# A change to a kernel

A Trainium2 kernel in Tile. Each change is traced through the code before it is run; then its result is given, and at the end why.

## The reference

~~~python
import math
import jax, jax.numpy as jnp
from jax import lax
import numpy as np
D_MODEL = 2048
BATCH = 1
SEQ = 512
DEPTH = 1
DEC_BATCH = 1
DEC_SEQ = 64
PAST_LEN = 512
CHUNK = 64
N_HEADS = 8
HEAD_DIM = 128
ATTN_W = N_HEADS * HEAD_DIM
CONV_GROUPS = 8
CONV_CH = D_MODEL - ATTN_W
CONV_WIDTH = 3
IN_COLS = 3 * ATTN_W + 3 * CONV_CH
D_FF = ((8 * D_MODEL + 3 * 256 - 1) // (3 * 256)) * 256
QBLOCK = 128
EPS = 1e-6
kernel_name = "stick_breaking_shortconv_hybrid_stream_step"
def rmsnorm(x, g):
    xf = x.astype(jnp.float32)
    y = xf * lax.rsqrt(jnp.mean(xf * xf, axis=-1, keepdims=True) + EPS) * g.astype(jnp.float32)
    return y.astype(x.dtype)
def stick_breaking(q, k, v, q_pos, k_pos):
    z = jnp.einsum('bqhd,bkhd->bhqk', q.astype(jnp.float32), k.astype(jnp.float32)) / math.sqrt(HEAD_DIM)
    mask = (k_pos[None, :] < q_pos[:, None])[None, None]
    log_1mb = jnp.where(mask, jax.nn.log_sigmoid(-z), 0.0)
    after = lax.cumsum(log_1mb, axis=3, reverse=True) - log_1mb
    w = jnp.where(mask, jnp.exp(jax.nn.log_sigmoid(z) + after), 0.0)
    return jnp.einsum('bhqk,bkhd->bqhd', w.astype(v.dtype), v)
def stick_breaking_blocks(q, k, v, q_offset):
    B, T, H, Dh = q.shape
    k_pos = jnp.arange(k.shape[1])
    if T <= QBLOCK:
        return stick_breaking(q, k, v, q_offset + jnp.arange(T), k_pos)
    nb = T // QBLOCK
    qb = q.reshape(B, nb, QBLOCK, H, Dh).transpose(1, 0, 2, 3, 4)
    starts = q_offset + jnp.arange(nb) * QBLOCK
    out = lax.map(lambda a: stick_breaking(a[0], k, v, a[1] + jnp.arange(QBLOCK), k_pos), (qb, starts))
    return out.transpose(1, 0, 2, 3, 4).reshape(B, T, H, Dh)
def hybrid_layer(x, k_past, v_past, conv_past, g_norm1, w_in, g_q, g_k, conv_w,
                 g_attn_out, g_conv_out, w_out, g_norm2, w_gate, w_up, w_down):
    B, T, _ = x.shape
    P = k_past.shape[1]
    hn = rmsnorm(x, g_norm1)
    proj = hn @ w_in
    q, k, v, gb, gc, hc = jnp.split(proj, [ATTN_W, 2 * ATTN_W, 3 * ATTN_W,
                                           3 * ATTN_W + CONV_CH, 3 * ATTN_W + 2 * CONV_CH], axis=-1)
    q = rmsnorm(q.reshape(B, T, N_HEADS, HEAD_DIM), g_q)
    k = rmsnorm(k.reshape(B, T, N_HEADS, HEAD_DIM), g_k)
    v = v.reshape(B, T, N_HEADS, HEAD_DIM)
    k_all = jnp.concatenate([k_past.astype(k.dtype), k], axis=1)
    v_all = jnp.concatenate([v_past.astype(v.dtype), v], axis=1)
    o_attn = stick_breaking_blocks(q, k_all, v_all, P).reshape(B, T, ATTN_W)
    u = gc * hc
    padded = jnp.concatenate([conv_past.astype(u.dtype), u], axis=1)
    conv = (conv_w[0] * padded[:, 0:T] + conv_w[1] * padded[:, 1:T + 1]
            + conv_w[2] * padded[:, 2:T + 2])
    o_conv = gb * conv
    new_conv = padded[:, -(CONV_WIDTH - 1):]
    mix = jnp.concatenate([rmsnorm(o_attn, g_attn_out), rmsnorm(o_conv, g_conv_out)], axis=-1)
    x = x + mix @ w_out
    h2 = rmsnorm(x, g_norm2)
    x = x + (jax.nn.silu(h2 @ w_gate) * (h2 @ w_up)) @ w_down
    return x, k, v, new_conv
def setup_inputs(seed: int = 0) -> dict:
    key = jax.random.key(seed)
    ks = jax.random.split(key, 20)
    f32 = jnp.float32
    nrm = lambda k, shape, s: jax.random.normal(k, shape, f32) * s
    return {
        "x_prompt": nrm(ks[0], (BATCH, SEQ, D_MODEL), 1.0),
        "x_sample": nrm(ks[1], (DEC_BATCH, DEC_SEQ, D_MODEL), 1.0),
        "cache_k": nrm(ks[2], (DEPTH, DEC_BATCH, PAST_LEN, N_HEADS, HEAD_DIM), 1.0),
        "cache_v": nrm(ks[3], (DEPTH, DEC_BATCH, PAST_LEN, N_HEADS, HEAD_DIM), 1.0),
        "state_conv": nrm(ks[4], (DEPTH, DEC_BATCH, CONV_WIDTH - 1, CONV_CH), 1.0),
        "g_norm1": 1.0 + nrm(ks[5], (DEPTH, D_MODEL), 0.01),
        "w_in": nrm(ks[6], (DEPTH, D_MODEL, IN_COLS), D_MODEL ** -0.5),
        "g_q": 1.0 + nrm(ks[7], (DEPTH, HEAD_DIM), 0.01),
        "g_k": 1.0 + nrm(ks[8], (DEPTH, HEAD_DIM), 0.01),
        "conv_w": nrm(ks[9], (DEPTH, CONV_WIDTH, CONV_CH), CONV_WIDTH ** -0.5),
        "g_attn_out": 1.0 + nrm(ks[10], (DEPTH, ATTN_W), 0.01),
        "g_conv_out": 1.0 + nrm(ks[11], (DEPTH, CONV_CH), 0.01),
        "w_out": nrm(ks[12], (DEPTH, D_MODEL, D_MODEL), D_MODEL ** -0.5),
        "g_norm2": 1.0 + nrm(ks[13], (DEPTH, D_MODEL), 0.01),
        "w_gate": nrm(ks[14], (DEPTH, D_MODEL, D_FF), D_MODEL ** -0.5),
        "w_up": nrm(ks[15], (DEPTH, D_MODEL, D_FF), D_MODEL ** -0.5),
        "w_down": nrm(ks[16], (DEPTH, D_FF, D_MODEL), D_FF ** -0.5),
    }
def reference(x_prompt, x_sample, cache_k, cache_v, state_conv, g_norm1, w_in, g_q, g_k,
              conv_w, g_attn_out, g_conv_out, w_out, g_norm2, w_gate, w_up, w_down):
    yp, ys = x_prompt, x_sample
    kp_l, vp_l, cp_l, ks_l, vs_l, cs_l = [], [], [], [], [], []
    for l in range(DEPTH):
        wts = (g_norm1[l], w_in[l], g_q[l], g_k[l], conv_w[l], g_attn_out[l], g_conv_out[l],
               w_out[l], g_norm2[l], w_gate[l], w_up[l], w_down[l])
        kp0 = jnp.zeros((yp.shape[0], 0, N_HEADS, HEAD_DIM), yp.dtype)
        cp0 = jnp.zeros((yp.shape[0], CONV_WIDTH - 1, CONV_CH), yp.dtype)
        yp, kp, vp, cp = hybrid_layer(yp, kp0, kp0, cp0, *wts)
        ys, kn, vn, cn = hybrid_layer(ys, cache_k[l], cache_v[l], state_conv[l], *wts)
        kp_l.append(kp); vp_l.append(vp); cp_l.append(cp)
        ks_l.append(kn); vs_l.append(vn); cs_l.append(cn)
    k_prompt = jnp.stack(kp_l); v_prompt = jnp.stack(vp_l); conv_prompt = jnp.stack(cp_l)
    k_sample = jnp.stack(ks_l); v_sample = jnp.stack(vs_l); conv_sample = jnp.stack(cs_l)
    return (yp, ys, k_prompt, v_prompt, conv_prompt, k_sample, v_sample, conv_sample)
_drawn_inputs = setup_inputs
def setup_inputs(seed=0):
    import zlib
    import numpy as np
    out = dict(_drawn_inputs(seed))
    spreads = {}
    factors = {'g_norm1': 3.739,
     'g_q': 8.0,
     'g_k': 5.404,
     'g_attn_out': 47.129,
     'g_conv_out': 43.536,
     'g_norm2': 31.593,
     'state_conv': 3.977}
    for name, (base, spread) in spreads.items():
        noise = np.random.default_rng([zlib.crc32(name.encode()), seed]).standard_normal(out[name].shape)
        drawn = base * np.exp(spread * noise) if base else spread * noise
        out[name] = __import__('jax').numpy.asarray(drawn.astype(out[name].dtype))
    for name, factor in factors.items():
        out[name] = (out[name] * factor).astype(out[name].dtype)
    return out
~~~

## The kernel

This version passes the check below. Parts that the changes do not touch are left out, as marked.

~~~python
import heapq
import math
from contextlib import ExitStack
import concourse.bass as bass
import concourse.tile as tile
from concourse import mybir
from concourse.masks import make_identity
from concourse._compat import with_exitstack
F32 = mybir.dt.float32
F32R = mybir.dt.float32r
AF = mybir.ActivationFunctionType
ALU = mybir.AluOpType
PSUM = bass.MemoryType.PSUM
P = 128
TP = 512
TS = 64
T = TP + TS
HALF = T // 2
HALVES = ((0, HALF), (HALF, T))
D = 2048
KD = D // P
# ... lines 22 to 26 left out
NFF = FF // P
# ... lines 28 to 31 left out
NP = KD // 2
NFP = NFF // 2
# ... lines 34 to 48 left out
NA = len(HEADS_A)
def down_calls():
# ... lines 51 to 56 left out
    assert gone == NFP
    return calls
class Pipeline:
    def __init__(self):
        self.now, self.seq, self.heap = 0, 0, []
    def spawn(self, gen, delay=0):
        self.seq += 1
        heapq.heappush(self.heap, (self.now + delay, self.seq, gen))
    def run_due(self):
        while self.heap and self.heap[0][0] <= self.now:
            gen = heapq.heappop(self.heap)[2]
            try:
                self.spawn(gen, next(gen))
            except StopIteration:
                pass
    def tick(self):
        self.now += 1
        self.run_due()
    def flush(self):
        while self.heap:
            self.now = max(self.now, self.heap[0][0])
            self.run_due()
@with_exitstack
def tile_hybrid_stream_step(
# ... lines 81 to 83 left out
    g_attn_out, g_conv_out, w_out, g_norm2, w_gate, w_up, w_down,
    y_prompt, y_sample, k_prompt, v_prompt, conv_prompt, k_sample, v_sample, conv_sample,
):
    nc = tc.nc
    mm = nc.tensor.matmul
    xp, xs = x_prompt[0], x_sample[0]
    ck, cv = cache_k[0, 0], cache_v[0, 0]
    w_in, w_out, w_gate, w_up, w_down = w_in[0], w_out[0], w_gate[0], w_up[0], w_down[0]
# ... lines 92 to 95 left out
    const = ctx.enter_context(tc.tile_pool(name="const", bufs=1, side="left"))
    wpool = ctx.enter_context(tc.tile_pool(name="wpool", bufs=2, side="left"))
    rpool = ctx.enter_context(tc.tile_pool(name="rpool", bufs=1, side="left"))
    tmp = tc.alloc_tile_pool(name="tmpa", bufs=2, side="left")
    rpad = ctx.enter_context(tc.tile_pool(name="rpad", bufs=1, side="right"))
    rpad.tile([P, 56], F32, name="rpad_t")
    ypool = tc.alloc_tile_pool(name="ypool", bufs=1, reuse_waits="tile", side="right")
    tpool = tc.alloc_tile_pool(name="tpool", bufs=1, reuse_waits="tile", side="right")
    xpool = tc.alloc_tile_pool(name="xpool", bufs=1, side="right")
    lpool = tc.alloc_tile_pool(name="lpool", bufs=1, reuse_waits="tile", side="left")
    xt_dram = tc.dram_tile([KD, P, T], F32, name="xt_dram")
    x2_dram = tc.dram_tile([KD, P, T], F32, name="x2_dram")
    hid_dram = tc.dram_tile([NFP, 2 * FORMS, P, HALF], F32, name="hid_dram")
    qk_dram = tc.dram_tile([NH, 2, P, T], F32, name="qk_dram")
    v_dram = tc.dram_tile([NH, P, 5, P], F32, name="v_dram")
    mixc_dram = tc.dram_tile([NG, P, 2, T], F32, name="mixc_dram")
    ps_pj = ctx.enter_context(tc.tile_pool(name="ps_pj", bufs=3, space=PSUM))
    ps_z = tc.alloc_tile_pool(name="ps_z", bufs=1, space=PSUM)
    def misc(name):
        return ps_z.tile([P, 512], F32, tag="misc", name=name, bufs=2)
    specs = []
    for half in (1, 0):
# ... lines 118 to 128 stand in the diff
    NU = len(gu)
    UNITS.update(enumerate(gu))
    first_block = len(specs)
    ready = []
    raw_tile = {"A": wpool.tile([P, 2, 2048], F32, tag="raw", name="raw_a", bufs=1)}
    def weight_raw(i):
        src, nk, ncol = specs[i]
        raw = raw_tile["A"][:, i % 2, : nk * ncol]
        return raw, raw.rearrange("p (k c) -> p k c", k=nk), src
    def weight_split(i):
        nk, ncol = specs[i][1:]
        hi = wpool.tile([P, 2048], F32R, tag="whi", name=f"whi{i}")[:, : nk * ncol]
        lo = wpool.tile([P, 2048], F32R, tag="wlo", name=f"wlo{i}")[:, : nk * ncol]
        ready.append((hi.rearrange("p (k c) -> p k c", k=nk), lo.rearrange("p (k c) -> p k c", k=nk)))
        return hi, lo
    def weight_parts(raw, hi, lo, a, b, lo_eng):
        nc.scalar.copy(out=hi[:, a:b], in_=raw[:, a:b])
        lo_eng.tensor_tensor(out=lo[:, a:b], in0=raw[:, a:b], in1=hi[:, a:b].bitcast(F32), op=ALU.subtract)
    raws = {}
    def load_weight():
        i = len(raws)
        raws[i], raw3, src = weight_raw(i)
        nc.sync.dma_start(out=raw3, in_=src)
    def split_weight(lo_eng):
        raw = raws[len(ready)]
        n = specs[len(ready)][1] * specs[len(ready)][2]
        hi, lo = weight_split(len(ready))
        for a in range(0, n, 1024):
            weight_parts(raw, hi, lo, a, a + 1024, lo_eng)
    pos = [0]
    def next_weight():
        i = pos[0]
        pos[0] += 1
        end = first_block
        while len(raws) < min(i + 2, end):
            load_weight()
        while len(ready) < min(i + 2, end):
            split_weight(nc.vector)
        while len(raws) < min(i + 3, end):
            load_weight()
        out = ready[i]
        ready[i] = None
        return out
    pipe = Pipeline()
    def product(ps, whi, wlo, csl, frame, nk, a, b):
        for k in range(nk):
            xhi, xlo = frame(k)
            for n, (w_, x_) in enumerate(((whi, xhi), (wlo, xhi), (whi, xlo))):
                mm(ps, w_[:, k, csl], x_[:, a:b], start=(k == 0 and n == 0), stop=(k == nk - 1 and n == 2))
            pipe.tick()
    def split(hi, lo, src, lo_eng=None):
        nc.scalar.copy(out=hi, in_=src)
        (lo_eng or nc.vector).tensor_tensor(out=lo, in0=src, in1=hi.bitcast(F32), op=ALU.subtract)
    def parts(name, bufs=2):
        t = tmp.tile([P, 2, HALF], F32R, tag="hl", name=name, bufs=bufs)
# ... lines 184 to 209 left out
    def col(name, i=0):
        return vec[:, rows[name] + i : rows[name] + i + 1]
    def rsqrt_mean(dst, src, n, width):
        ms = tmp.tile([P, HALF], F32, tag="ms", name="ms", bufs=1)[:, :width]
# ... lines 214 to 223 left out
        mm(ps, oner, src_hi, start=True, stop=False)
        mm(ps, oner, src_lo, start=False, stop=True)
# ... lines 226 to 228 left out
    wanted = [(-NA, 0), (1 - NA, 0), (-NA, 1), (1 - NA, 1)] + [(n, c) for n in range(2 - NA, 0) for c in range(2)]
# ... lines 230 to 237 left out
    hold = []
    def source(n, c):
        kind, i, a, m = UNITS[n]
# ... lines 241 to 248 left out
    def load_columns(gone=(), one=False):
        free.extend(gone)
        while wanted and room(*wanted[0]) and (one or not hold):
            n, c = wanted.pop(0)
            one = False
            src, wide_, m = source(n, c)
            halves = room(n, c)
            for h in halves:
                free.remove(h)
            t = raw_tile[halves[0][0]]
            t = t[:, halves[0][1], :] if len(halves) == 1 else t.rearrange("p h e -> p (h e)")
            t = t[:, : 2 * m * wide_]
            nc.sync.dma_start(out=t.rearrange("p (k e) -> p k e", e=wide_), in_=src)
            if c is None:
                v = t.rearrange("p (j s h c) -> p j s h c", s=2, h=2, c=P)
                region[n, 0], region[n, 1] = (v[:, :, :, 0, :], halves), (v[:, :, :, 1, :], ())
            else:
                region[n, c] = t.rearrange("p (j s c) -> p j s c", s=2, c=P), halves
# ... lines 267 to 269 left out
    spool = [lpool]
    def weight_sums(n):
        st, m, tt = unit[n], UNITS[n][3], nc.vector.tensor_tensor
        st["a21"], st["a22"] = (region[n, 1][0][:, :, q, :] for q in range(2))
        st["s1"] = spool[0].tile([P, NP, P], F32, tag="s1", name="s1")[:, :m]
# ... lines 275 to 283 left out
    def prepare(n, p_):
        st = unit.setdefault(n, {"summed": -1, "split": set()})
        m = UNITS[n][3]
        if p_ == 1:
            st["a11"], st["a12"] = (region[n, 0][0][:, :, q, :] for q in range(2))
        if p_ == 6:
            while st["summed"] not in (6, 3):
                one_sum(n)
        if p_ == 3:
            while st["summed"] != 3:
                one_sum(n)
        src = {1: "a11", 2: "a12", 3: "a12", 4: "a22", 5: "s1", 6: "a11", 7: "a21"}[p_]
        slot_turn[0] += 1
        whl = wpool.tile([P, 2, NP, P], F32R, tag=("whi", "wlo")[slot_turn[0] % 2], name="whl")[:, :, :m]
        split(whl[:, 0], whl[:, 1], st[src])
        operand[n, p_] = whl
        st["split"].add(p_)
        if n >= NGU:
            if p_ == 1:
                summing.append(n)
            if summing and p_ != 2:
                k = summing[0]
                if unit[k]["summed"] != 6 or p_ == 6:
                    one_sum(k)
                if unit[k]["summed"] == 3:
                    summing.pop(0)
            if p_ in (3, 4):
                st["gone"] = st.get("gone", 0) + 1
                if st["gone"] == 2:
                    load_columns(region.pop((n, 0))[1])
            return
        for c, need in enumerate(({1, 2, 6, 3}, {5, 7, 4})):
            if p_ in need and need <= st["split"]:
                load_columns(region.pop((n, c))[1])
    def one_sum(n):
        st = unit[n]
        if "sums" not in st:
            st["sums"] = weight_sums(n)
        st["summed"] = next(st["sums"]) or 0
    def multiply(ps, n, p_, start):
        whl, xs_ = operand.pop((n, p_)), frames(n, p_)
        for j, (xh, xl) in enumerate(xs_):
            for q, (w_, x_) in enumerate(((0, xh), (1, xh), (0, xl))):
                mm(ps, whl[:, w_, j, :], x_, start=(start and j == 0 and q == 0),
                   stop=(j == len(xs_) - 1 and q == 2), skip_group_check=True)
            pipe.tick()
    def frames(n, p_):
        kind, _, a, m = UNITS[n]
        if n < 0:
            return [a_frame(p_, j) for j in range(NP)]
        if kind == "down":
            return [(slots[a + j][p_ - 1][:, 0, :], slots[a + j][p_ - 1][:, 1, :]) for j in range(m)]
        if p_ < 3:
            return h2a[p_ - 1 :: 2]
        if p_ == 3:
            return b22s
        return [(frame_sum(p_, j, 0), frame_sum(p_, j, 1)) for j in range(m)]
    def run(n, p_, early=False):
        st = unit[n]
        kind, fp = UNITS[n][:2]
        def kept(tag):
            t = tmp.tile([P, HALF], F32, tag=tag, name="part", bufs=1)
            nc.scalar.copy(out=t, in_=st["y"])
            return t
        def done(c, i, ps, part=None):
            if n < 0:
                a_finish(n, c, i, ps, part)
            elif kind != "down":
                finish(kind, fp, c, i, ps, part)
            elif n in last:
                store_y(n, c, i)
        def add(c, i, ps, part=None):
            if kind != "down":
                return
            if n in first:
                if part is not None:
                    nc.vector.tensor_tensor(out=acc[fp, c, i], in0=ps, in1=part, op=ALU.add)
                else:
                    nc.scalar.copy(out=acc[fp, c, i], in_=ps)
                return
            if ps is not None:
                nc.vector.tensor_tensor(out=acc[fp, c, i], in0=ps, in1=acc[fp, c, i], op=ALU.add)
            if part is not None:
                nc.gpsimd.tensor_tensor(out=acc[fp, c, i], in0=acc[fp, c, i], in1=part, op=ALU.add)
        if kind == "down" and p_ == 1 and n in first:
            take_blocks(fp)
        later = kind == "down" and n not in first
        if p_ == 1:
            st["y"] = ps_pj.tile([P, HALF], F32, tag="pj", name="psy")
# ... lines 373 to 379 stand in the diff
        elif p_ == 6:
            multiply(st["y"], n, 6, False)
            st["u2"] = kept("ms" if n == NGU - 1 else "t")
            if later:
                add(1, 0, None, st["u2"])
        elif p_ == 7:
            st["w"] = ps_z.tile([P, 512], F32, tag=f"z{n % 2 + 1}", name="psw")[:, :HALF]
            multiply(st["w"], n, 7, True)
            if later:
                add(1, 1, st["w"])
            if "u4" in st:
                done(1, 1, st["w"], st["u4"])
        elif p_ == 5:
            multiply(st["y"], n, 5, False)
            st["u4"] = kept("acc")
            if early:
# ... lines 396 to 399 left out
        elif p_ == 3 and early:
            st["v"] = ps_pj.tile([P, HALF], F32, tag="pj", name="psv")
            multiply(st["v"], n, 3, True)
        elif p_ == 3:
# ... lines 404 to 411 left out
    b11 = xpool.tile([P, NP, 2, HALF], F32R, name="b11")
    bod = xpool.tile([P, NP, 2, 2, HALF], F32R, name="bod")
    b12a = lpool.tile([P, NP - 1, 2, HALF], F32R, tag="rb", name="b12a")
    b12b = lpool.tile([P, 2, HALF], F32R, tag="s1", name="b12b")
    vecs = lpool.tile([P, T + 4], F32, tag="u", name="vecs")
    vraw, g1raw = vecs[:, :P], vecs[:KD, P : 2 * P]
# ... lines 418 to 420 left out
    def a_frame(p_, j):
        if p_ == 1:
            t = b11[:, j]
        elif p_ in (2, 3):
            t = bod[:, j, p_ - 2]
        elif p_ in (5, 6):
# ... lines 427 to 431 left out
    XCH = ((0, 1), (1, 2)) + tuple((k, k + 2) for k in range(2, KD, 2))
# ... lines 433 to 441 left out
        t = tmp.tile([P, 2, HALF], F32, tag="hl", name="xsn", bufs=3).rearrange("p i t -> p (i t)")
# ... lines 443 to 477 left out
    def x_sums(j, tag):
        st = stp[j]
        ev, od = st[:, 0], st[:, 1]
        ge, go = g1c[:, 2 * j : 2 * j + 1], g1c[:, 2 * j + 1 : 2 * j + 2]
        b11s = tmp.tile([P, HALF], F32, tag="ms", name="b11s", bufs=1)
        b22s = tmp.tile([P, HALF], F32, tag="t", name="b22s", bufs=1)
        nc.scalar.activation(out=b11s, in_=ev[:, :HALF], func=AF.Copy, scale=ge)
        nc.scalar.activation(out=b22s, in_=od[:, HALF:], func=AF.Copy, scale=go)
        ta, tb = (tmp.tile([P, 2, HALF], F32, tag=tag, name="tab", bufs=3 if tag == "hl" else 2) for _ in range(2))
        t1, t2, t3, t4 = ta[:, 0], ta[:, 1], tb[:, 0], tb[:, 1]
# ... lines 488 to 491 left out
        two = t12a[j] = tpool.tile([P, 2, 2, HALF], F32R, tag=f"t{j}", name=f"t12a_{j}")
# ... lines 493 to 506 left out
    def e_tile(name):
        return tmp.tile([P, 2, HALF], F32, tag="e", name=name).rearrange("p i t -> p (i t)")
    def hl_tile(name):
        return tmp.tile([P, 2, HALF], F32, tag="hl", name=name, bufs=3).rearrange("p i t -> p (i t)")
    LAG = 3
    with tc.manual_schedule(engines={mybir.EngineType.Activation, mybir.EngineType.DVE, mybir.EngineType.SP}):
        wv = {}
        def raw0(q):
            return raw_tile["A"][:, q // 2, q % 2 * 1024 : (q % 2 + 1) * 1024]
# ... lines 516 to 519 left out
        def split_wv(v, q):
            if q % 2 == 0:
                wv[v, q // 2] = [wpool.tile([P, 2048], F32R, tag=tag, name=tag) for tag in ("whi", "wlo")]
            hi, lo = (t[:, q % 2 * 1024 : (q % 2 + 1) * 1024] for t in wv[v, q // 2])
# ... lines 524 to 546 left out
        v0ps = [[ps_pj.tile([P, HALF], F32, tag="pj", name="pj") if (c, i) != (1, 1) else
                 ps_z.tile([P, 512], F32, tag="z2", name="pjz")[:, :HALF] for i in range(2)] for c in range(2)]
# ... lines 549 to 562 left out
        for kt in range(KD + LAG):
# ... lines 564 to 596 left out
        v1ps = [[ps_z.tile([P, 512], F32, tag=f"z{i}", name="pjz")[:, :HALF] for i in range(2)],
                [ps_pj.tile([P, HALF], F32, tag="pj", name="pj") for i in range(2)]]
        load_columns([("A", 0)])
        for kt in range(KD):
# ... lines 601 to 622 left out
        R1 = rpool.tile([P, T], F32, tag="R", name="R1", bufs=2)
# ... lines 624 to 630 left out
    def tokens(E, dst, dst_s, dram, lag):
# ... lines 632 to 635 left out
        ta = hl_tile("tok")[:, :TP]
        nc.scalar.copy(out=ta, in_=pa)
        ta = ta.rearrange("p (i d) -> p i d", d=P)
# ... lines 639 to 644 left out
        tb = hl_tile("tokz")[:, :P]
# ... lines 646 to 655 left out
    def normed(n, h, c, a, b, s2, E):
        yield 17
        ms = ss = channel_sums(s2[:, 0], s2[:, 1], a, b, "ss")
# ... lines 659 to 681 left out
    def a_done(n, c, i, ps, part):
        kind, g = UNITS[n][:2]
        a, b = HALVES[i]
        if kind in ("v", "qk"):
# ... lines 686 to 695 left out
                s2 = tmp.tile([P, 2, HALF], F32R, tag="hl", name="s2", bufs=3)
# ... lines 697 to 745 left out
        m = tmp.tile([P, 2, HALF], F32R, tag="hl", name="mc", bufs=3)
        src = ps
        if part is not None:
            nc.vector.tensor_tensor(out=o_, in0=ps, in1=part, op=ALU.add)
            src = o_
# ... lines 751 to 753 left out
        if not accc:
            accc.append(rpool.tile([P, T], F32, tag="R", name="accc", bufs=2))
# ... lines 756 to 770 left out
    raw_tile["B"] = lpool.tile([P, 2, 2048], F32, tag="rb", name="raw_b")
# ... lines 772 to 775 left out
    order = [(-NA, 1), (-NA, 2), (1 - NA, 1), (1 - NA, 2), (-NA, 3), (-NA, 6), (-NA, 5), (1 - NA, 3), (-NA, 7), (-NA, 4),
# ... lines 777 to 782 left out
    early = {-NA, 1 - NA, -1}
    mixc = []
    for k_ in range(2, 4):
        prepare(*order[k_])
    for k_, (n, p_) in enumerate(order):
        run(n, p_, n in early)
        if k_ + 4 < len(order):
            prepare(*order[k_ + 4])
            if order[k_ + 4] in ((-2, 3), (-1, 6)):
                load_weight()
        if (n, p_) == (-1, 3):
            xpool.release()
            cpool = tc.alloc_tile_pool(name="cpool", bufs=1, reuse_waits="tile", side="right")
# ... lines 796 to 801 left out
    lpool.release()
    bpool = tc.alloc_tile_pool(name="bpool", bufs=1, reuse_waits="tile", side="left")
# ... lines 804 to 818 left out
    def load_qk(h):
# ... lines 820 to 822 left out
        split(qh, ql, qf[:, :TP])
        split(kh, kl, kf[:, :TP])
# ... lines 825 to 831 left out
    trif = trir.bitcast(F32)
    nc.gpsimd.affine_select(out=m01, in_=onef, compare_op=ALU.is_ge, fill=0.0, base=-1,
                            pattern=[[1, P]], channel_multiplier=-1)
    nc.vector.tensor_scalar(out=mneg, in0=m01, scalar1=-NEG, scalar2=NEG, op0=ALU.mult, op1=ALU.add)
    nc.gpsimd.affine_select(out=s01, in_=onef[:, :TS], compare_op=ALU.is_ge, fill=0.0, base=TS - 1,
                            pattern=[[1, TS]], channel_multiplier=-1)
    nc.gpsimd.memset(s01[:TS, :], 0.0)
    nc.vector.tensor_scalar(out=sneg, in0=s01, scalar1=-NEG, scalar2=NEG, op0=ALU.mult, op1=ALU.add)
    x2t = []
    for j in range(NP):
        x2t.append(ypool.tile([P, 2, T], F32, tag=f"y{j}", name=f"x2_{j}"))
        nc.sync.dma_start(out=x2t[j], in_=xt_dram[2 * j : 2 * j + 2].rearrange("k p t -> p k t"))
    mixa = []
    for h in range(NH):
        t = tpool.tile([P, 2, T], F32R, tag=f"t{h}", name=f"mixa{h}")
# ... lines 847 to 855 stand in the diff
                    ps = ps_pj.tile([P, HALF], F32, tag="pj", name="pjo")
                    product(ps, whi, wlo, slice(j * P, (j + 1) * P), frame, 8, a, b)
                    nc.vector.tensor_tensor(out=ps, in0=ps, in1=R[:, a:b], op=ALU.mult)
                    nc.vector.tensor_tensor(out=x2(kt)[:, a:b], in0=ps, in1=x2(kt)[:, a:b], op=ALU.add)
                if after:
                    after(kt)
    Rc = rpool.tile([P, T], F32, tag="R", name="Rc", bufs=2)
    def group_scale(acc_, R, bufs):
        p_ = []
        for a, b in HALVES:
            s2 = tmp.tile([P, 2, HALF], F32R, tag="hl", name="s2g", bufs=bufs)
            split(s2[:, 0], s2[:, 1], acc_[:, a:b])
            p_.append(s2)
        yield 4
        for s2, (a, b) in zip(p_, HALVES):
            ss = channel_sums(s2[:, 0], s2[:, 1], a, b, "ssg")
            rsqrt_mean(R[:, a:b], ss, 8 * P, HALF)
    def state_out():
        yield 9
        pst = misc("ps_state")
# ... lines 876 to 880 left out
    def softplus(dst, ps, scratch):
        nc.scalar.activation(out=scratch, in_=ps, func=AF.Abs)
        nc.scalar.activation(out=scratch, in_=scratch, func=AF.Exp, scale=-1.0)
# ... lines 884 to 887 left out
    def open_b():
        bt["accA"] = rpool.tile([P, T], F32, tag="R", name="accA", bufs=2)
        hl = [tmp.tile([P, 2, HALF], dt, tag="hl", name="hbl", bufs=3).rearrange("p i t -> p (i t)") for dt in (F32, F32, F32R)]
        e_, v_ = (tmp.tile([P, 2, HALF], F32R, tag="e", name="hbe").rearrange("p i t -> p (i t)")[:, :512] for _ in range(2))
        bt["pr"], bt["sp"] = [pr0, hl[0][:, :384], pr2], hl[1]
        bt["s1h"], bt["s1l"] = (hl[2][:, q * 256 : (q + 1) * 256] for q in range(2))
# ... lines 894 to 898 left out
    def load_v(h):
        nc.sync.dma_start(out=vtok, in_=v_dram[h])
        nc.sync.dma_start(out=cV, in_=cv[:, h, :].rearrange("(i p) d -> p i d", p=P))
        split(bt["v2"][:, 0], bt["v2"][:, 1], vtok[:, 0:2, :])
        split(bt["vh"][2], bt["vl"][2], vtok[:, 2, :])
    def keys_cached():
        kc = misc("kc")
# ... lines 906 to 910 left out
    def attend(h):
# ... lines 912 to 914 left out
        def scores(i):
            kk, q0 = slice(i * P, (i + 1) * P), i * P
# ... lines 917 to 979 left out
        mm(zb[3], trif, pb[3], stop=False, **kw)
        mm(zb[2][:, P:], neg1f, pb[3], stop=False, **kw)
        mm(zb[2], trir, ph[2], stop=False, **kw)
        mm(zb[2], trir, pl[2], stop=True, **kw)
        weights(2)
        yield 4
        mm(zb[1], trir, ph[1], stop=False, **kw)
        mm(zb[1], trir, pl[1], stop=False, **kw)
# ... lines 988 to 991 left out
        mm(zb[0], trir, ph[0], stop=False, **kw)
        mm(zb[0], trir, pl[0], stop=False, **kw)
# ... lines 994 to 996 left out
        hi, lo = mixa[h]
        ga, accA = col("ga", h), bt["accA"]
        sq = [tmp.tile([P, HALF], F32, tag=tag, name="sqa", bufs=1) for tag in ("ms", "t")]
        def mixed(ps, a, b):
            nc.scalar.activation(out=hi[:, a:b], in_=ps, func=AF.Copy, scale=ga)
            nc.vector.scalar_tensor_tensor(out=lo[:, a:b], in0=ps, scalar=ga, in1=hi[:, a:b].bitcast(F32),
                                           op0=ALU.mult, op1=ALU.subtract)
        yield 2
        vh, vl = bt["vh"], bt["vl"]
        po = misc("po")
        mm(po[:, 384:512], vtok[:, 3, :], pb[3], start=True, stop=False, skip_group_check=True)
        for i in (2, 1, 0):
            for n, (a_, b_) in enumerate(((vh, ph), (vl, ph), (vh, pl))):
                mm(po[:, i * P : 512], a_[i], b_[i][:, : 512 - i * P], stop=(i == 0 and n == 2), **kw)
            if i == 2:
                yield 1
                sample_weights()
                yield 2
            elif i == 1:
                yield 3
# ... lines 1017 to 1019 left out
        yield 1
        os_ = misc("os")
        for b in range(5):
            lv = vtok[:, 4, :] if b == 4 else cV[:, b, :]
            mm(os_[:, :P], lv, ws[:, b * TS : b * TS + P], start=(b == 0), stop=(b == 4))
        mixed(os_[:, TS:P], TP, T)
        nc.scalar.activation(out=sq[1][:, TP - HALF :], in_=os_[:, TS:P], func=AF.Square)
        for q, (a, b) in enumerate(HALVES):
# ... lines 1028 to 1034 left out
    def heads():
        yield 9
        open_b()
        yield 3
        for h in range(NH):
            pipe.spawn(attend(h))
            yield PERIOD
    pipe.spawn(group_scale(accc[0], Rc, 3))
    pipe.spawn(state_out())
    pipe.spawn(heads())
    out_proj(lambda k: (mixc[:, k, 0, :], mixc[:, k, 1, :]), Rc)
    pipe.flush()
    accA = bt["accA"]
    cpool.release()
    bpool.release()
    tmp.release()
    tmp = tc.alloc_tile_pool(name="tmp", bufs=2, reuse_waits="tile", side="left")
    lpad = tc.alloc_tile_pool(name="lpad", bufs=1, side="left")
    lpad.tile([P, 64], F32, name="lpad_t")
    Ra = rpool.tile([P, T], F32, tag="R", name="Ra", bufs=2)
    pipe.spawn(group_scale(accA, Ra, 2))
    h2pool = tc.alloc_tile_pool(name="h2pool", bufs=1, reuse_waits="tile", side="left")
    SB = 2 * FORMS
    h2s = [h2pool.tile([P, n * SB, HALF], F32R, tag=f"s{n}", name=f"h2_s{n}") for n in (2, 1)]
    h2z = h2pool.tile([P, 3 * KD - 3 * SB, HALF], F32R, tag="z", name="h2_z")
    places = [h2s[0][:, q, :] for q in range(2 * SB)] + [h2z[:, q, :] for q in range(6)]
# ... lines 1061 to 1136 stand in the diff
    def put_form(fp, n, src):
        if fp == NFP - 1 and n > 3:
            t = spare.pop(0)()
        else:
            t = tmp.tile([P, 2, HALF], F32R, tag="hl", name="form")
        split(t[:, 0], t[:, 1], src)
        q = nc.gpsimd if fp == NFP - 1 else nc.sync
        q.dma_start(out=hid_dram[fp][2 * n - 2 : 2 * n].rearrange("f p t -> p f t"), in_=t.bitcast(F32))
    def put_forms(fp, c, i):
        h = hid[fp]
        def both(a, b, out, op=ALU.subtract):
            (nc.vector if fp else nc.gpsimd).tensor_tensor(out=out, in0=a, in1=b, op=op)
        if (c, i) != (0, 1):
            put_form(fp, {(0, 0): 1, (1, 0): 2, (1, 1): 3}[c, i], h[c, i])
        if "t1" not in h and (0, 0) in h and (0, 1) in h:
            h["t1"] = h[0, 0]
            both(h[0, 1], h[0, 0], h["t1"])
            put_form(fp, 5, h["t1"])
        if "t2" not in h and "t1" in h and (1, 1) in h:
            both(h[0, 1], h[1, 1], h[0, 1])
            put_form(fp, 7, h[0, 1])
            h["t2"] = h[1, 1]
            both(h[1, 1], h["t1"], h["t2"])
            put_form(fp, 6, h["t2"])
        if "t2" in h and (1, 0) in h:
            both(h[1, 0], h["t2"], h[1, 0])
            put_form(fp, 4, h[1, 0])
            del hid[fp]
    def finish(kind, fp, c, i, ps, part=None):
        a, b = HALVES[i]
        if kind == "gate":
            s = gates[c, i] = tmp.tile([P, HALF], F32, tag="r" if i else "y", name="gs")
        else:
            s = tmp.tile([P, HALF], F32, tag="sq", name="ut") if c == i else h2pool.tile([P, HALF], F32, tag="hx", name="ux", bufs=2)
        if part is None:
            nc.vector.tensor_tensor(out=s, in0=ps, in1=R2[:, a:b], op=ALU.mult)
        else:
            nc.vector.tensor_tensor(out=s, in0=ps, in1=part, op=ALU.add)
            nc.vector.tensor_tensor(out=s, in0=s, in1=R2[:, a:b], op=ALU.mult)
        if kind == "gate":
            nc.scalar.activation(out=s, in_=s, func=AF.Silu)
            return
# ... lines 1179 to 1216 stand in the diff
        if n == NGU - 1:
            order += [(n, 3), (n, 4), (n + 1, 1), (n + 1, 2), (n + 1, 6), (n + 1, 7), (n + 1, 5)]
            continue
        if n + 1 < NU:
            order.append((n + 1, 1))
        order += [(n, 3), (n, 4)]
        if n + 1 < NU:
            order += [(n + 1, p_) for p_ in (2, 6, 7, 5)]
    visits = {d: [n for n in range(NGU, NU) if UNITS[n][1] == d] for d in range(DC)}
    first, last = {v[0] for v in visits.values()}, {v[-1] for v in visits.values()}
    residual = {}
    for d, v in visits.items():
        n = next(a for a, b in zip(v, v[1:]) if a >= NGU + 10 and b >= a + 4)
        residual.setdefault(n + 1, []).append(d)
    acc = {}
    down = {}
    def take_blocks(d):
# ... lines 1234 to 1237 left out
        elif d < 3:
            t = down["t"] if d == 1 else ypool.tile([P, 4, HALF], F32, tag=f"y{NP - 1}", name=f"acc{d}")
            four = [t[:, q, :] for q in range(4)]
        elif d < 6:
            four = [pool.tile([P, HALF], F32, tag=tag, name=f"acc{d}", bufs=2)
                    for pool, tag in (((tmp, "y"), (tmp, "r")) if d == 4 else ((tmp, "sq"), (h2pool, "hx")))
                    for _ in range(2)]
        else:
            pool, tag = (tmp, "hl") if d == 6 else (rpool, "R")
            two = [pool.tile([P, 2, HALF], F32, tag=tag, name=f"acc{d}", bufs=2) for _ in range(2)]
            four = [t[:, q, :] for t in two for q in range(2)]
        for q, ap in enumerate(four):
            acc[d, q // 2, q % 2] = ap
    def spare_tile(name, q):
        if name not in down:
            pool, n, tag = {"z": (h2pool, 6, "z"), "t": (tpool, 4, "t12z"), "ax": (down["pool"], 2, "ax")}[name]
            down[name] = pool.tile([P, n, HALF], F32, tag=tag, name=f"acc_{name}")
        return down[name][:, 2 * q : 2 * q + 2, :].bitcast(F32R)
    for name, q in (("ax", 0), ("t", 0), ("t", 1), ("z", 2)):
        spare.append(lambda name=name, q=q: spare_tile(name, q))
    def add_residual(d):
        for c in range(2):
            for i, (a, b) in enumerate(HALVES):
                nc.gpsimd.dma_start(out=acc[d, c, i], in_=x2_dram[2 * d + c][:, a:b], accum_op=ALU.add)
    def load_pair(p):
        q = p % SLOTS
        if q in (3, 6):
            slots[p] = [t34[f][:, q // 6] for f in range(FORMS)]
# ... lines 1266 to 1269 left out
        if q in (2, 4):
            t = t12[:, 1 - q // 4].rearrange("p j f t -> p (j f) t")
# ... lines 1272 to 1275 left out
    def store_y(n, c, i):
        d = UNITS[n][1]
        src, cs, f0 = acc[d, c, i], slice((2 * d + c) * P, (2 * d + c + 1) * P), HALVES[i][0]
# ... lines 1279 to 1285 left out
        def work():
            yield 9
            po = misc("pot")[:, : 3 * P]
            for q in range(3):
                w = min(P, HALF - q * P)
                nc.tensor.transpose(po[:w, q * P : (q + 1) * P], src[:, q * P : q * P + w], ident)
            yield 3
            ob = src[:, : 2 * P].rearrange("p (i c) -> p i c", c=P)
            nc.scalar.copy(out=ob, in_=po[:, : 2 * P].rearrange("p (i c) -> p i c", c=P))
            obs = down["pool"].tile([r, P], F32, tag="obs", name="obs", bufs=2)
            nc.scalar.copy(out=obs, in_=po[:r, 2 * P :])
            yield 4
            if i == 0:
                nc.sync.dma_start(out=yp[: 2 * P, cs].rearrange("(i p) c -> p i c", p=P), in_=ob)
            else:
                put(f0, ob[:, 0, :])
                put(f0 + P, ob[:, 1, :])
            put(f0 + 2 * P, obs)
        pipe.spawn(work())
    turned = {(NGU - 1, 2): (0, 1), (NGU - 1, 6): (2, "w"), (NGU - 1, 7): (3, "w"), (NGU - 1, 5): (4,), (NGU - 1, 3): (5,)}
    PACE = 24
    pairs = []
# ... lines 1308 to 1314 stand in the diff
            hold.append(True)
# ... lines 1316 to 1322 stand in the diff
            if p == "w":
                load_columns(one=True)
            else:
                load_pair(p)
        if (n, p_) == (NGU - 1, 4):
            pairs.append(6)
            since = -16
            hold.clear()
            load_columns()
        if n >= NGU:
            pairs += calls[n - NGU] if p_ == 4 else ()
            since += UNITS[n][3]
            if pairs and since >= PACE:
                load_pair(pairs.pop(0))
                since = 0
# ... lines 1338 to 1341 left out
    pipe.flush()
    mode.close()
    down["pool"].release()
    tpool.release()
    ypool.release()
    w2pool.release()
    ps_z.release()
    h2pool.release()
    lpad.release()
    tmp.release()
_INS = ["x_prompt", "x_sample", "cache_k", "cache_v", "state_conv", "g_norm1", "w_in", "g_q", "g_k", "conv_w",
        "g_attn_out", "g_conv_out", "w_out", "g_norm2", "w_gate", "w_up", "w_down"]
# ... lines 1354 to 1356 left out
def kernel(**inputs):
# ... lines 1358 to 1364 left out
    for name in _INS:
        a = _np.ascontiguousarray(inputs[name])
        arrays[f"in_{name}_dram"] = a
        args.append(nc.dram_tensor(f"in_{name}_dram", a.shape, _mybir.dt.from_np(a.dtype), kind="ExternalInput").ap())
    for i, (shape, dtype) in enumerate(_OUTS):
        dt = _mybir.dt.from_np(_np.dtype(dtype))
        args.append(nc.dram_tensor(f"out_{i}_dram", shape, dt, kind="ExternalOutput").ap())
# ... lines 1372 to 1375 left out
~~~

## The check

Each version is built for the chip and then run in the instruction-level simulator with its race detector on. The run must end, and the outputs must be finite and agree with the reference within bounds. A version can fail by a data race, a semaphore race, a deadlock, NaN or inf, wrong values, a read of memory that it has not written, or a refusal by the build. The simulator fills memory that was never written with NaN and refuses most reads of bytes that still belong to an earlier tile. Tile gives a tile its slot at its first write; tiles of one tag take their slots in the order in which the code first writes them, while other ready work may be reordered; a deadlock over slots is found when the kernel is built. The race detector takes semaphore waits and drains, with what follows from them, as order. Queue order serves between TensorE's matmuls and transposes, except in the row-tile case below; on another engine it does not order a compute instruction's write after an earlier compute instruction's read, whatever the distance. It also counts as data races, when nothing orders them, two engines on one PSUM bank and 32-partition quadrant, reads included; two matmuls from different row tiles of one tiling mode into one bank and quadrant; and two Pool instructions in which different Q7 cores both read or both write the same 16 partitions, the cores being counted from each operand's start partition. A wait on an engine's compute instruction covers its earlier compute instructions. Most reads of SBUF or PSUM bytes last written under another tensor's name are refused, padding included.

## Change 1, to the kernel above

~~~diff
--- before.py
+++ after.py
@@ -118,11 +118,8 @@
         for c in range(D // 256):
             specs.append((w_out[half * AW : (half + 1) * AW, c * 256 : (c + 1) * 256]
                           .rearrange("(k p) c -> p k c", p=P), NH, 256))
-    for w in (w_gate, w_up):
-        for kk in range(2):
-            specs.append((w[kk * 1024 : (kk + 1) * 1024, 0:256].rearrange("(k p) c -> p k c", p=P), 8, 256))
     UNITS = {n - NA: (kind, i, 0, NP) for n, (kind, i) in enumerate(HEADS_A)}
-    gu = [(kind, fp, 0, NP) for fp in range(1, NFP) for kind in ("gate", "up")]
+    gu = [(kind, fp, 0, NP) for fp in range(NFP) for kind in ("gate", "up")]
     NGU = len(gu)
     calls = down_calls()
     gu += [("down", d, a, b - a) for d, a, b in DOWN]
@@ -373,7 +370,8 @@
             multiply(st["y"], n, 1, True)
             st["p1"] = kept("ms")
         elif p_ == 2:
-            x = ps_z.tile([P, 512], F32, tag="z0", name="psx2")[:, :HALF]
+            x = misc("psx2") if n == 1 else ps_z.tile([P, 512], F32, tag="z0", name="psx2")
+            x = x[:, :HALF]
             multiply(x, n, 2, True)
             add(0, 0, x, st["p1"])
             done(0, 0, x, st["p1"])
@@ -847,9 +845,11 @@
         mixa.append((t[:, 0, :], t[:, 1, :]))
     def x2(kt):
         return x2t[kt // 2][:, kt % 2, :]
-    def out_proj(frame, R, after=None):
+    def out_proj(frame, R, after=None, before=None):
         for c in range(D // 256):
             whi, wlo = next_weight()
+            if before:
+                before(c)
             for j in range(2):
                 kt = 2 * c + j
                 for a, b in HALVES:
@@ -1061,76 +1061,94 @@
     places += [h2s[1][:, q, :] for q in range(SB)]
     h2a = [(places[2 * k], places[2 * k + 1]) for k in range(KD)]
     b22s = [(places[2 * k], places[2 * k + 1]) for k in range(KD, KD + NP)]
-    b12pool = tc.alloc_tile_pool(name="b12pool", bufs=1, reuse_waits="tile", side="left")
-    b12h = b12pool.tile([P, NP, HALF], F32R, name="b12h")
-    b12l = b12pool.tile([P, NP, HALF], F32R, name="b12l")
-    acc2 = [b12pool.tile([P, HALF], F32, name=f"acc2_{i}") for i in range(2)]
-    def h2(kt, i):
-        if i == 0:
-            return h2a[kt]
-        return b22s[kt // 2] if kt % 2 else (b12h[:, kt // 2, :], b12l[:, kt // 2, :])
+    w2pool = tc.alloc_tile_pool(name="w2pool", bufs=1, reuse_waits="tile", side="left")
+    spool[0] = w2pool
+    raw_tile["B"] = w2pool.tile([P, 2, 2048], F32, name="raw_b")
+    w2pool.tile([P, NP, P], F32, tag="s1", name="s1_0")
+    apool = tc.alloc_tile_pool(name="apool", bufs=1, reuse_waits="tile", side="left")
+    acc2 = [apool.tile([P, HALF], F32, name=f"acc2_{i}") for i in range(2)]
+    wanted += [(0, 1), (1, 1), (0, 0), (1, 0)] + [(n, c) for n in range(2, NGU) for c in range(2)]
+    wanted += [(n, None) for n in range(NGU, NU)]
+    t12_dram = tc.dram_tile([2, NP, P, 2, HALF], F32, name="t12_dram")
+    t34 = []
+    def frame_sums(j):
+        ev, od = x2(2 * j), x2(2 * j + 1)
+        ge, go = col("g2", 2 * j), col("g2", 2 * j + 1)
+        b11 = tmp.tile([P, HALF], F32, tag="ms", name="b11", bufs=1)
+        b22 = tmp.tile([P, HALF], F32, tag="t", name="b22", bufs=1)
+        nc.scalar.activation(out=b11, in_=ev[:, :HALF], func=AF.Copy, scale=ge)
+        nc.scalar.activation(out=b22, in_=od[:, HALF:], func=AF.Copy, scale=go)
+        t1, t2 = (tmp.tile([P, HALF], F32, tag="y", name="ta") for _ in range(2))
+        t3, t4 = (tmp.tile([P, HALF], F32, tag="r", name="tb") for _ in range(2))
+        nc.vector.scalar_tensor_tensor(out=t1, in0=ev[:, HALF:], scalar=ge, in1=b11, op0=ALU.mult, op1=ALU.subtract)
+        nc.gpsimd.tensor_tensor(out=t2, in0=b22, in1=t1, op=ALU.subtract)
+        nc.vector.scalar_tensor_tensor(out=t3, in0=ev[:, HALF:], scalar=ge, in1=b22, op0=ALU.mult, op1=ALU.subtract)
+        yield 4
+        nc.vector.scalar_tensor_tensor(out=t4, in0=od[:, :HALF], scalar=go, in1=t2, op0=ALU.mult, op1=ALU.subtract)
+        for q, t in enumerate((t1, t2)):
+            form = tmp.tile([P, 2, HALF], F32R, tag="hl", name="t12f")
+            split(form[:, 0], form[:, 1], t)
+            nc.sync.dma_start(out=t12_dram[q, j], in_=form.bitcast(F32))
+        yield 4
+        t34.append(ypool.tile([P, 2, 2, HALF], F32R, tag=f"y{j}", name=f"t34_{j}"))
+        for q, t in enumerate((t3, t4)):
+            split(t34[j][:, q, 0], t34[j][:, q, 1], t)
     def after_b2(kt):
         for i, (a, b) in enumerate(HALVES):
-            hi, lo = h2(kt, i)
             src = x2(kt)[:, a:b]
-            nc.scalar.activation(out=hi, in_=src, func=AF.Copy, scale=col("g2", kt))
-            nc.vector.scalar_tensor_tensor(out=lo, in0=src, scalar=col("g2", kt), in1=hi.bitcast(F32),
-                                           op0=ALU.mult, op1=ALU.subtract)
+            if i == 0 or kt % 2:
+                hi, lo = h2a[kt] if i == 0 else b22s[kt // 2]
+                nc.scalar.activation(out=hi, in_=src, func=AF.Copy, scale=col("g2", kt))
+                nc.vector.scalar_tensor_tensor(out=lo, in0=src, scalar=col("g2", kt), in1=hi.bitcast(F32),
+                                               op0=ALU.mult, op1=ALU.subtract)
             if kt == 0:
                 nc.scalar.activation(out=acc2[i], in_=src, func=AF.Square)
             else:
                 sq = tmp.tile([P, HALF], F32, tag="sq", name="sq2")
                 nc.scalar.activation(out=sq, in_=src, func=AF.Square)
                 nc.gpsimd.tensor_tensor(out=acc2[i], in0=acc2[i], in1=sq, op=ALU.add)
-        if kt % 4 == 3:
-            m = kt // 4
-            for k in (4 * m, 4 * m + 2):
-                nc.sync.dma_start(out=x2_dram[k : k + 2].rearrange("k p t -> p k t"), in_=x2t[k // 2])
-    out_proj(lambda k: mixa[k], Ra, after_b2)
+        if kt % 2:
+            nc.sync.dma_start(out=x2_dram[kt - 1 : kt + 1].rearrange("k p t -> p k t"), in_=x2t[kt // 2])
+            pipe.spawn(frame_sums(kt // 2), 5)
+        if kt == KD - 2:
+            prepare(0, 1)
+            prepare(0, 2)
+            for _ in range(2):
+                one_sum(0)
+    def before_b2(c):
+        if c == 3:
+            load_columns([("B", 0), ("B", 1)])
+        elif c == D // 256 - 2:
+            load_columns([("A", 0)])
+        elif c == D // 256 - 1:
+            load_columns([("A", 1)])
+    out_proj(lambda k: mixa[k], Ra, after_b2, before_b2)
     R2 = rpool.tile([P, T], F32, tag="R", name="R2", bufs=2)
     parts2 = []
     for i in range(2):
         sh, sl = parts("sq2")
         split(sh, sl, acc2[i])
         parts2.append((sh, sl))
+    apool.release()
     def row_scale2():
+        yield 12
         for i, (a, b) in enumerate(HALVES):
             ss = channel_sums(*parts2[i], a, b, "ss2")
             rsqrt_mean(R2[:, a:b], ss, D, HALF)
+    pipe.spawn(row_scale2())
     tpool.release()
     tpool = tc.alloc_tile_pool(name="tpool", bufs=1, reuse_waits="tile", side="right")
     t12 = tpool.tile([P, 2, NP - 1, 2, HALF], F32R, name="t12")
     t12z = tpool.tile([P, 2, 2, HALF], F32R, tag="t12z", name="t12z")
-    t34 = []
+    def load_t12(q):
+        yield (8, 14)[1 - q]
+        nc.sync.dma_start(out=t12[:, q].bitcast(F32), in_=t12_dram[q, : NP - 1].rearrange("j p f t -> p j f t"))
+        nc.sync.dma_start(out=t12z[:, q].bitcast(F32), in_=t12_dram[q, NP - 1])
+    for q in (1, 0):
+        pipe.spawn(load_t12(q))
     def frame_sum(p_, j, f):
         q = {5: 0, 6: 1, 7: 0, 4: 1}[p_]
         return t34[j][:, q, f, :] if p_ in (7, 4) else t12[:, q, j, f, :] if j < NP - 1 else t12z[:, q, f, :]
-    turn = [0]
-    def ps_tile(name):
-        turn[0] += 1
-        if turn[0] % 2:
-            return ps_pj.tile([P, HALF], F32, tag="pj", name=name)
-        return ps_z.tile([P, 512], F32, tag=f"z{turn[0] // 2 % 3}", name=name)[:, :HALF]
-    def frame_sums():
-        for j in range(NP):
-            ev, od = x2(2 * j), x2(2 * j + 1)
-            ge, go = col("g2", 2 * j), col("g2", 2 * j + 1)
-            b11 = tmp.tile([P, HALF], F32, tag="ms", name="b11", bufs=1)
-            b22 = tmp.tile([P, HALF], F32, tag="t", name="b22", bufs=1)
-            nc.scalar.activation(out=b11, in_=ev[:, :HALF], func=AF.Copy, scale=ge)
-            nc.scalar.activation(out=b22, in_=od[:, HALF:], func=AF.Copy, scale=go)
-            ta = b12pool.tile([P, 2, HALF], F32, tag="ta", name="ta")
-            tb = b12pool.tile([P, 2, HALF], F32, tag="tb", name="tb")
-            t1, t2, t3, t4 = ta[:, 0], ta[:, 1], tb[:, 0], tb[:, 1]
-            nc.vector.scalar_tensor_tensor(out=t1, in0=ev[:, HALF:], scalar=ge, in1=b11, op0=ALU.mult, op1=ALU.subtract)
-            nc.gpsimd.tensor_tensor(out=t2, in0=b22, in1=t1, op=ALU.subtract)
-            nc.vector.scalar_tensor_tensor(out=t3, in0=ev[:, HALF:], scalar=ge, in1=b22, op0=ALU.mult, op1=ALU.subtract)
-            nc.vector.scalar_tensor_tensor(out=t4, in0=od[:, :HALF], scalar=go, in1=t2, op0=ALU.mult, op1=ALU.subtract)
-            two = t12[:, :, j] if j < NP - 1 else t12z
-            split(two[:, :, 0, :], two[:, :, 1, :], ta)
-            t34.append(ypool.tile([P, 2, 2, HALF], F32R, tag=f"y{j}", name=f"t34_{j}"))
-            split(t34[j][:, :, 0, :], t34[j][:, :, 1, :], tb)
-            yield 9
     gates = {}
     hid = {}
     spare = []
@@ -1179,38 +1197,11 @@
         nc.vector.tensor_tensor(out=s, in0=s, in1=gates.pop((c, i)), op=ALU.mult)
         hid.setdefault(fp, {})[c, i] = s
         put_forms(fp, c, i)
-    def wide(kind, hold=None):
-        pss = {}
-        for kk in range(2):
-            whi, wlo = next_weight()
-            for i, j in ((1, 0), (1, 1), (0, 0), (0, 1)):
-                if kk == 0:
-                    pss[j, i] = ps_tile("pw")
-                for k in range(8):
-                    xh, xl = h2(8 * kk + k, i)
-                    for n, (w_, x_) in enumerate(((whi, xh), (wlo, xh), (whi, xl))):
-                        mm(pss[j, i], w_[:, k, j * P : (j + 1) * P], x_,
-                           start=(kk == 0 and k == 0 and n == 0), stop=(kk == 1 and k == 7 and n == 2))
-                    pipe.tick()
-                if kk == 1:
-                    finish(kind, 0, j, i, pss[j, i])
-            if hold and kk == 0:
-                hold()
-    pipe.spawn(frame_sums(), 20)
-    wanted += [(0, 0), (1, 0), (0, 1), (1, 1)] + [(n, c) for n in range(2, NGU) for c in range(2)]
-    wanted += [(n, None) for n in range(NGU, NU)]
-    wide("gate", row_scale2)
-    load_columns([("A", 0)])
-    wide("up", lambda: load_columns([("A", 1)]))
-    pipe.flush()
-    b12pool.release()
-    w2pool = tc.alloc_tile_pool(name="w2pool", bufs=1, reuse_waits="tile", side="left")
-    spool[0] = w2pool
-    raw_tile["B"] = w2pool.tile([P, 2, 2048], F32, name="raw_b")
-    load_columns([("B", 0), ("B", 1)])
     slots = {}
-    order = [(0, 1), (0, 2), (1, 1), (1, 2), (0, 6), (0, 7), (0, 5), (0, 3), (0, 4), (1, 6), (1, 7), (1, 5)]
-    for n in range(1, NU):
+    order = [(0, 1), (0, 2), (1, 1), (1, 2), (0, 3), (0, 6), (0, 5), (1, 3), (0, 7), (0, 4),
+             (1, 6), (1, 5), (1, 7), (2, 1), (1, 4), (2, 2), (2, 6), (2, 7), (2, 5)]
+    early = {0, 1}
+    for n in range(2, NU):
         if n == NGU - 2:
             order += [(n + 1, 1), (n + 1, 2), (n, 3), (n + 1, 6), (n + 1, 7), (n + 1, 5), (n, 4)]
             continue
@@ -1308,7 +1299,7 @@
     since = 0
     mode = ExitStack()
     AHEAD = 4
-    for k_ in range(AHEAD):
+    for k_ in range(2, AHEAD):
         prepare(*order[k_])
     for k_, (n, p_) in enumerate(order):
         if (n, p_) == (NGU - 1, 1):
@@ -1316,7 +1307,7 @@
             mode.enter_context(tc.manual_schedule(engines={mybir.EngineType.Activation, mybir.EngineType.DVE,
                                                            mybir.EngineType.SP, mybir.EngineType.Pool}))
             down["pool"] = tc.alloc_tile_pool(name="dpool", bufs=1, reuse_waits="tile", side="left")
-        run(n, p_)
+        run(n, p_, n in early)
         if k_ + AHEAD < len(order):
             prepare(*order[k_ + AHEAD])
         for p in turned.get((n, p_), ()):
~~~

### Trace

1. Hunks in order.
 - Hunk 1: drops the four gate/up blocks from `specs`. It now holds 2 x 8 = 16 `w_out` blocks, so `first_block` = 16. `gu` starts at `fp` 0.
 - Hunk 2: `psx2` of unit 1 moves from PSUM tag `z0` to `misc`.
 - Hunk 3: `out_proj` gets a `before(c)` hook.
 - Hunk 4: `b12pool` goes. `w2pool` (`raw_b`, tag `s1`) and `apool` (`acc2`) come. `t12_dram` [2, 8, P, 2, 288] is new. `frame_sums(j)` becomes one generator per pair, using tags `ms`, `t`, `y`, `r`, `hl`. `after_b2` spawns it. `before_b2` loads columns. `load_t12` fills `t12` and `t12z` by DMA.
 - Hunk 5: `wide` goes, and `order` gets new head entries with `early = {0, 1}`.
 - Hunks 6 and 7: prepares 0 and 1 move into `after_b2`, and `run` receives `early`.

2. Do the raw halves of "A" get reused too soon? The second `out_proj` takes i = 8..15. At i = 13, `next_weight` splits through index 14 and loads index 15. At i = 14 it splits index 15. `before_b2(6)` then loads (0,0) over A half 0 (block 14, already split), and `before_b2(7)` loads (1,0) over half 1 (block 15, split at i = 14). B halves take (0,1) and (1,1) at c = 3. `raw_tile["B"]` exists by then. The splits precede the overwriting DMAs in code, so Tile orders them. The bodies of `room` and `free` are left out.

3. Do `prepare(0, 1)` and `prepare(0, 2)` at kt = 14 find operands and slots? kt = 14 is c = 7, j = 0, after (0,0) was loaded at c = 6. Tags `whi` and `wlo` have two slots each; blocks 14 and 15 hold them. Block 14 has no reader after c = 6. The two prepares take one slot of each tag, and prepares 2 and 3 later take block 15's. `one_sum(0)` reads columns (0,1) and (0,0), both loaded. It writes `s1` in `w2pool`, whose space the unwritten `s1_0` reserved before `apool` was opened. The rest of `weight_sums` is left out. Closed on the printed lines.

4. Does the new order keep columns and PSUM straight? Column (0,0) is freed when {1,2,6,3} are split, at the prepare of (0,6) after run 1, so (2,0) loads then. (0,1) is freed at the prepare of (0,4), after run 5, for (2,1). `prepare(2, 1)` comes after run 9, so both are loaded. The `pj` tag has three slots: y0, y1 and v0 fill them. After (0,5), y0 and v0 can go, and (1,3) takes one. Unit 0 uses z1 for p7 and unit 1 uses z2. The early branch at lines 396 to 399 is left out. Unit 1's `s1` is first written at `prepare(1, 3)`, after `prepare(0, 5)` split unit 0's. No conflict appears.

5. Does `finish` read `R2` before its write? Let N be `pipe.now` when `out_proj` returns. `row_scale2` is first run at N+1, yields 12, and emits `channel_sums` and `rsqrt_mean` at N+13. `run(0, 1)` spends ticks N+1..N+8 and `run(0, 2)` N+9..N+16; `finish` for (0,0) follows N+16. `R2` is written first in code.

6. Can `ms` (bufs=1) lock up? `kept("ms")` writes `p1` after N+8; `rsqrt_mean` wants the same slot at N+13. The reader of `p1` is `in0=ps, in1=part, op=ALU.add`, which does not need `R2`; only the next multiply does. The manual schedule does not cover this stretch, so the add is ready work that may go ahead of the blocked write. Similarly `hl`: `parts2` holds both slots until the sums' matmuls, while the forms of pair 7 ask at N+9. Those matmuls need only `parts2` and `misc`, so they free the slots. No cycle.

7. `acc2` is read by `split(sh, sl, acc2[i])` before `apool.release()`, which is the top of the left stack. `dpool` comes later in the manual section. `b12pool` held 18432 + 2304 + 4608 = 25344 bytes per partition; the printed replacement is 16384 + 4096 + 2304 = 22784, so it is smaller. Closes.

8. Who writes `t12_dram` before `load_t12` reads it? The writer is the second step of `frame_sums(j)`: `nc.sync.dma_start(out=t12_dram[q, j], in_=form.bitcast(F32))`, both q, after the first `yield 4`. The reader is `in_=t12_dram[q, : NP - 1]` and `in_=t12_dram[q, NP - 1]`.
 - First pairs: pair 0 is spawned at kt = 1, more than 200 ticks before N.
 - Middle and late: pair 6 is spawned at kt = 13. kt 14 and 15 each take two products of 8 ticks, so its spawn is at N-32 and its write at N-23. In time.
 - Last pair: pair 7 is spawned by `after_b2(15)` at now = N with delay 5. No line printed between that and the `load_t12` spawns ticks the pipe; ticks come from `product` and `multiply`.

9. Heap for pair 7, entries (time, seq). `frame_sums(7)` sits at N+5. `load_t12(1)` is pushed at N with delay 0. At tick N+1 its first step yields `(8, 14)[1 - q]` with q = 1, index 0, so 8: it is pushed again at time N+9 with a seq taken at N+1. At N+5 `frame_sums(7)` runs its first step and yields 4: pushed at N+9 with a seq taken at N+5. Both are due at N+9. `heapq` compares seq next, and the smaller seq belongs to `load_t12(1)`. So at N+9 the load is emitted first and the writes of `t12_dram[0, 7]` and `t12_dram[1, 7]` second. Does q = 0 escape? Its yield is 14, due N+15, after the writes. Only q = 1 is hit.

10. Effect. `t12z[:, 1]` is loaded from `t12_dram[1, 7]`, which no earlier instruction wrote; that buffer is new and has no other writer. Tile takes program order, so the later write becomes a write after a read and waits for the load: the wrong order is enforced, not raced. `frame_sum(6, 7, f)` returns `t12z[:, 1, f, :]`, and p6 of every gate and up unit uses it, starting at (0,6). The Trainium skill's DMA page says that a dependent DMA must wait on the earlier one's semaphore; here no such wait can arise, since the write comes later in code. The bytes are never-written memory, NaN by the simulator's fill.

11. Remaining place: `t34_7` is written at N+13, its first reader being p7 of unit 0 (order index 8, after N+64). That closes, as does pair 7's q = 0 form.

12. Ranking. Steps 2 to 7 show no build refusal, lock or race on the printed lines. Step 9 is certain on every schedule: the tie at N+9 puts the read of `t12_dram[1, 7]` before its only write. The forecast is a read of memory never written, which would otherwise surface as NaN through p6.

Verdict before the run: it reads memory that it has not written, or goes out of bounds (chance of passing: 6 in 100).

### Result

The version produced NaN or inf.

~~~text
NonfiniteError: t12_dram_8841 has 73728 nan elements, 100%
~~~

## Trying a fix

Trace step 9 found this fault. The message's 73728 elements are P x 2 x HALF = 128 x 2 x 288, all of `t12_dram[1, 7]`, read by `load_t12(1)` at N+9 ahead of its only write. The repair can emit that load after N+9; q = 0 already does.

~~~diff
--- before.py
+++ after.py
@@ -1142,5 +1142,5 @@
     t12z = tpool.tile([P, 2, 2, HALF], F32R, tag="t12z", name="t12z")
     def load_t12(q):
-        yield (8, 14)[1 - q]
+        yield (10, 14)[1 - q]
         nc.sync.dma_start(out=t12[:, q].bitcast(F32), in_=t12_dram[q, : NP - 1].rearrange("j p f t -> p j f t"))
         nc.sync.dma_start(out=t12z[:, q].bitcast(F32), in_=t12_dram[q, NP - 1])
~~~

The q = 1 load now comes at N+11, two ticks after pair 7's writes at N+9, so Tile makes it wait for them. Its first reader, p6 of unit 0, starts after five products, at N+40. The forms wait for `hl` slots that `channel_sums` frees at N+13; those matmuls need nothing from the load, so no cycle arises. No space is added. The remaining risk is a second fault in the new order or its left-out early branches that the NaN hid. Chance of passing: 85 in 100.

The patched version passed the check.

The run confirms that emitting the q = 1 load two ticks later closes the fault in the simulator, and that no second fault was hidden; the patched version was not run on a chip. The patch cures the fault and adds only the missing order. It also emits the `t12[:, 1]` load, which brings pairs 0 to 6, two ticks later, though only the `t12z[:, 1]` load of pair 7 had to come after the writes. A later `yield` for the `t12z` load alone would also serve.

## Why change 1 failed

Tile takes its order from the order of emission, so a load emitted before the only write of its bytes can never wait for that write. The rule comes from `heapq` order in the code and the notes on Tile. Before the change no DRAM tile stood between: `split` wrote the sums straight into `t12` and `t12z`, and `pipe.flush()` came before the products that read them. A chip would be harmed: whatever the DRAM held enters `frame_sum(6, 7, f)`.

The trace in hindsight. The cause was right, but the kind of report was not. Step 9 decided it, with step 8's writer list.

Step 12 is false in "which would otherwise surface as NaN through p6": the check reported the unwritten DRAM read as NaN, and the message names `t12_dram` itself, before any p6 product could carry it.

Steps 2, 3 and 4 leaned on unprinted bodies of `room`, `weight_sums` and the early branch. The patched version, which keeps those lines, settles for the simulator their doubts and step 6's `ms` and `hl` doubt.

To carry over. When a write and its read sit in generators on one tick heap, work out for each item, the last above all, which of the two is emitted first. Compare the due times, count the extra tick where a generator spawned between ticks with no delay first runs at the next tick, and break ties by `seq`.
